# A hybrid layer: feed-forward blocks, retention and recurrent mixer, gated embedding

A Trainium2 kernel in Tile, and a series of changes to it. Each change is traced through the code, then its result is given.

The layer runs a feed-forward block, a mixer of retention and a chunked recurrence, a second feed-forward block and a gated embedding, with large products formed by `mm3` from operands split into high and low float32r parts. In the mixer, eight units (four column groups, two halves each) pass through `rw_inputs`, `rw_operands`, `substitution`, `doublings` and `rw_chunks`, each a Python generator. A loop over steps s = -1 to 7 advances these generators by rank and by a modelled `clock`, and fills gaps with the `z_fill` and `w_out` matmuls; the order of advances is the order in which instructions are traced. `substitution` inverts small triangular blocks on the Vector engine row by row, in the single-slot tiles `ilt`, `ix` and `it`, and `self.substituting` admits one unit at a time. Tile derives the semaphores and grants a slot at a tile's first write.

## The inputs

The reference program's inputs, by name, type and shape:

~~~text
x: float32 [1, 1024, 1024]
p: float32 [1, 1, 1024, 256]
ffn1_w_gu: float32 [1, 1024, 5632]
ffn1_w_down: float32 [1, 2816, 1024]
ln1_g: float32 [1, 1024]
ln1_b: float32 [1, 1024]
w_in: float32 [1, 1024, 3872]
ret_gn_g: float32 [1, 512]
ret_gn_b: float32 [1, 512]
rw_mu: float32 [1, 1824]
rw_w0: float32 [1, 512]
rw_w_up: float32 [1, 64, 512]
rw_a0: float32 [1, 512]
rw_a_up: float32 [1, 64, 512]
rw_g_up: float32 [1, 160, 512]
rw_k_k: float32 [1, 512]
rw_k_a: float32 [1, 512]
rw_r_k: float32 [1, 8, 64]
rw_gn_g: float32 [1, 512]
rw_gn_b: float32 [1, 512]
w_out: float32 [1, 1024, 1024]
ln2_g: float32 [1, 1024]
ln2_b: float32 [1, 1024]
ffn2_w_gu: float32 [1, 1024, 5632]
ffn2_w_down: float32 [1, 2816, 1024]
ln3_g: float32 [1, 1024]
ln3_b: float32 [1, 1024]
ple_w_proj: float32 [1, 256, 1024]
ple_w_gate: float32 [1, 1024, 1024]
ple_b_gate: float32 [1, 1024]
~~~

## The kernel

This version passes the check below. Parts that the changes do not touch are left out, as marked.

~~~python
import math
from contextlib import ExitStack
import concourse.bass as bass
import concourse.tile as tile
from concourse import mybir
F32 = mybir.dt.float32
F32R = mybir.dt.float32r
AF = mybir.ActivationFunctionType
ALU = mybir.AluOpType
AX = mybir.AxisListType
PSUM = bass.MemoryType.PSUM
DRAM = bass.MemoryType.DRAM
P = 128
S = 1024
D = 1024
KT = D // P
TT = S // P
FF = 2816
NF = FF // P
NJ = NF // 2
HALF = 512
ALPHA = 2.0 ** 0.25
LN_EPS = 1e-5
FILL = {s: 0.9 for s in range(-1, 8)}
class Layer:
    def __init__(self, tc, A, ctx):
        self.tc, self.nc, self.A, self.ctx = tc, tc.nc, A, ctx
        self.marks = {}
    def pool(self, name, bufs=1, **kw):
        return self.tc.tile_pool(name=name, bufs=bufs, **(kw if kw.get("space") == DRAM else dict(kw, reuse_waits="tile")))
    def setup(self):
        nc, ctx = self.nc, self.ctx
        self.cpool = ctx.enter_context(self.pool("consts"))
        self.ident = self.cpool.tile([P, P], F32, name="ident")
        nc.sync.dma_start(self.ident, self.A["c_ident"])
        self.dpool = ctx.enter_context(self.pool("spill", space=DRAM))
    def split(self, hi, lo, src, eng=None):
        self.last_split = self.nc.scalar.copy(hi, src).ins
        (eng or self.nc.vector).tensor_tensor(out=lo, in0=src, in1=hi, op=ALU.subtract)
    def load_split(self, src_ap, shape, tag, name, bufs, pool, rbufs, eng, queue):
        raw = pool.tile([P] + shape, F32, tag="wraw", name=f"raw_{name}", bufs=rbufs)
        queue.dma_start(raw, src_ap)
        hi = pool.tile([P] + shape, F32R, tag=f"{tag}h", name=f"hi_{name}", bufs=bufs)
        lo = pool.tile([P] + shape, F32R, tag=f"{tag}l", name=f"lo_{name}", bufs=bufs)
        self.split(hi, lo, raw, eng)
        return hi, lo
    def mm3(self, ps, a, b, first, last):
        mm = self.nc.tensor.matmul
        mm(ps, a[0], b[0], start=first, stop=False)
        mm(ps, a[0], b[1], start=False, stop=False)
        mm(ps, a[1], b[0], start=False, stop=last)
    def new_xT(self, name, ctxs):
        self.xlo = [ctxs[i].enter_context(self.pool(f"{name}l{i}", side="right")) for i in range(2)]
        self.xhi = ctxs[2].enter_context(self.pool(name + "h", side="right"))
        hi = self.xhi.tile([P, KT, S], F32R, tag="xTh", name=f"{name}h")
        lo = [self.xlo[k // 4].tile([P, S], F32R, tag=f"xTl{k}", name=f"{name}l{k}") for k in range(KT)]
        return [hi[:, k] for k in range(KT)], lo
    def transpose_half(self, tiles, h, xT, pool, ppool, gb, tags):
        nc = self.nc
        sl = slice(h * HALF, (h + 1) * HALF)
        for k in range(KT):
            ps = ppool.tile([P, HALF], F32, tag=tags[k % len(tags)], name=f"tp{self.uid()}", bufs=1)
            for j in range(4):
                nc.tensor.transpose(ps[:, j * P:(j + 1) * P], tiles[4 * h + j][:, k * P:(k + 1) * P], self.ident)
            t = self.tpe.pop() if self.tpe else pool.tile([P, HALF], F32, tag="tpe", name=f"tpe{self.uid()}", bufs=2)
# ... lines 66 to 69 left out
    def ffn_w(self, nm, src, j, part, pool, first=False):
        nc = self.nc
        V, G = nc.vector, nc.gpsimd
        W = {}
        def load(f):
            c0 = part * FF + f * P
            r = pool.tile([P, KT, P], F32, tag="wraw", name=f"{nm}w{part}_{f}", bufs=4)
            nc.sync.dma_start(r, src[:, c0:c0 + P].rearrange("(k p) f -> p k f", p=P))
            return r[:, 0:4], r[:, 4:8]
        def put(n, a, eng):
            W[n] = tuple(pool.tile([P, 4, P], F32R, tag=f"w{q}", name=f"{nm}{n}{q}{part}_{j}", bufs=9) for q in "hl")
            self.split(*W[n], a, eng)
# ... lines 82 to 90 left out
        S1 = pool.tile([P, 4, P], F32, tag="s", name=f"{nm}S1{part}_{j}", bufs=5)
# ... lines 92 to 102 left out
        yield
        if not first:
            put("S3", S3, G)
            put("S1", S1, G)
        last = [lambda: put("A22", A22, G), lambda: sub(S4, A12, S2) and put("S4", S4, V)]
        for e in reversed(last) if first else last:
            e()
            yield
    PRODUCTS = {1: ("A11", "B11"), 2: ("A12", "B21"), 3: ("S4", "B22"), 4: ("A22", "T4"), 5: ("S1", "T1"),
                6: ("S2", "T2"), 7: ("S3", "T3")}
    def down_blocks(self, nm, w_down, wt, f, pool):
        nc = self.nc
        b11, b12, b22, b21 = [pool.tile([P, HALF], F32, tag="s", name=f"{nm}tb{f}_{i}", bufs=5) for i in range(4)]
# ... lines 116 to 121 left out
    def ffn_up(self, nm, X, xp, pool, pp, load, pair, release, w_gu, hd, hooks, w_down, wt, gb=None):
        nc = self.nc
        V, G_ = nc.vector, nc.gpsimd
# ... lines 125 to 136 left out
        def matmuls(s, i):
            a, b = self.PRODUCTS[i]
            ps = pp.tile([P, HALF], F32, tag="m", name=f"{nm}m{s.nm}_{i}", bufs=6)
            for k in range(4):
                self.mm3(ps, (s.W[a][0][:, k], s.W[a][1][:, k]), (X[b][0][:, k], X[b][1][:, k]), k == 0, k == 3)
            return ps
        add = lambda out, a, b, eng=V: eng.tensor_tensor(out=out, in0=a, in1=b, op=ALU.add)
        def silu(s):
            if s.part == 0:
                self.marks[nm, s.nm] = nc.scalar.activation(s.V, s.V, AF.Silu).ins
        def product(s, i):
            ps, v = matmuls(s, i), s.V
            done = s.done
            if i == 1:
                s.p1 = s.ep.tile([P, HALF], F32, tag="p1", name=f"{nm}p1{s.nm}", bufs=2)
# ... lines 152 to 180 left out
        tmp = lambda: pool.tile([P, HALF], F32, tag="s", name=f"{nm}t{self.uid()}", bufs=5)
        part = lambda n, k: (X[n][0][:, k], X[n][1][:, k])
        sub = lambda eng, o, a, b: eng.tensor_tensor(out=o, in0=a, in1=b, op=ALU.subtract)
        def transposed(src, k):
            ps = pp.tile([P, HALF], F32, tag="tp", name=f"{nm}tp{self.uid()}", bufs=2)
            for i in range(4):
                nc.tensor.transpose(ps[:, i * P:(i + 1) * P], src[i][:, k * P:(k + 1) * P], self.ident)
            return ps
        def place(dst, src, k, k0):
            kk = slice(k0 + k, k0 + k + 1)
            nc.scalar.activation(dst, transposed(src, k), AF.Identity, bias=gb[1][:, kk], scale=gb[0][:, kk])
        def rows():
            def block(n, src):
                for k in range(4):
                    self.split(*part(n, k), transposed(src, k))
            def subs(eng, out, x, y):
                for o in zip(out, x, y):
                    sub(eng, *o)
# ... lines 199 to 223 left out
        def columns():
# ... lines 225 to 230 left out
            A, C = (xp.tile([P, 4, HALF], F32, tag="T4" + e, name=nm + "B" + e) for e in "lh")
# ... lines 232 to 239 left out
            B, D_ = zip(*[pair(k) for k in range(4)])
# ... lines 241 to 261 left out
            X["T4"] = tuple(xp.tile([P, 4, HALF], F32R, tag="T4" + e, name=nm + "T4" + e) for e in "hl")
# ... lines 263 to 265 left out
        with ExitStack() as c1, ExitStack() as c2:
# ... lines 267 to 289 left out
            def room():
                release(1)
                ep = c1.enter_context(self.pool(nm + "e"))
                GU = [ep.tile([P, 4, HALF], F32, tag=t, name=f"{nm}{t[0]}0") for t in ("Ga", "U")]
# ... lines 294 to 337 left out
            for j in range(1, NJ):
                G = (ep2, ep)[j % 2 == 0].tile([P, 4, HALF], F32, tag="Gab"[0] + "ba"[j % 2 == 0], name=f"{nm}G{j}")
                U = ep.tile([P, 4, HALF], F32, tag="U", name=f"{nm}U{j}")
# ... lines 341 to 343 left out
                    def done(c, G=G, U=U, j=j):
                        V.tensor_tensor(out=G[:, c], in0=G[:, c], in1=U[:, c], op=ALU.mult)
                        if c < 3:
                            nc.gpsimd.dma_start(hd[c, j], G[:, c])
# ... lines 348 to 355 left out
    def ffn_down(self, nm, hd, w_down, wt, x, gb, acc, pool, pp, s2, U, half0, transposed0, last):
        nc = self.nc
        V, G = nc.vector, nc.gpsimd
        sc = 0.5 / ALPHA
        q = [slice(0, HALF), slice(HALF, D)]
        new = lambda tag, f: pool.tile([P, HALF], F32, tag=f"{tag}_{f}", name=f"{nm}{tag}_{f}_{self.uid()}")
        rings = {t: [pool.tile([P, HALF], F32 if t in ("hr", "wr") else F32R, tag=t, name=f"{nm}{t}_{i}", bufs=n)
                     for i in range(n)] for t, n in (("wr", 3), ("hr", 3), ("hh", 4), ("hl", 4), ("vh", 4), ("vl", 4))}
        def ring(t, nm_):
            if rings[t]:
                return rings[t].pop(0)
            dt = F32 if t in ("hr", "wr") else F32R
            return pool.tile([P, HALF], dt, tag=t, name=f"{nm}{t}{nm_}", bufs=3 if dt == F32 else 4)
        rights = [new("s1", f) for f in range(NJ)]
        lefts = list(s2)
        LAST = 4
# ... lines 372 to 387 left out
        LEFT = {1: 0, 2: 2, 3: 6, 4: 1, 5: 3, 6: 4, 7: 5}
        def left(i, f):
            t = ring("hr", f"{i}_{f}") if i == 1 and f < 3 else take(lefts, "s2", "hr", i, f)
            nc.sync.dma_start(t, hd[LEFT[i], f])
            return t
        bank_tiles = lambda s, i: [pp.tile([P, HALF], F32, tag=f"q{s}{t}", name=f"{nm}q{s}{t}_{i}", bufs=1) for t in range(4)]
# ... lines 394 to 424 left out
        def add(b, h, n):
            for t in range(4):
                a = acc[4 * h + t][:, q[n]]
                V.scalar_tensor_tensor(out=a, in0=b[t], scalar=sc, in1=a, op0=ALU.mult, op1=ALU.add)
        def addU(h, n):
            for t in range(4):
                a = acc[4 * h + t][:, q[n]]
                V.tensor_tensor(out=a, in0=a, in1=U[:, t], op=ALU.add)
        def onU(b):
            for t in range(4):
                V.scalar_tensor_tensor(out=U[:, t], in0=b[t], scalar=sc, in1=U[:, t], op0=ALU.mult, op1=ALU.add)
        def load_acc(t):
            nc.sync.dma_start(acc[t], x[t * P:(t + 1) * P, :])
        def affine(t):
            V.tensor_tensor(out=acc[t], in0=acc[t], in1=gb[1][0], op=ALU.mult)
            V.tensor_tensor(out=acc[t], in0=acc[t], in1=gb[1][1], op=ALU.add)
# ... lines 441 to 447 left out
        def mid5(f):
            if f in (1, 2, 3, 4):
                load_acc(f - 1)
            if gb and f in (4, 6, 8, 10):
                affine((f - 4) // 2)
# ... lines 453 to 470 left out
    def uid(self):
        self._uid = getattr(self, "_uid", 0) + 1
        return self._uid
    def layer_norm_stats(self, t, x, out, pool, eps, on_vector=False):
        nc = self.nc
        both = pool.tile([P, 32], F32, tag="gst", name=f"lnst{t}", bufs=2)
# ... lines 477 to 488 left out
    def col(self, v):
        if not hasattr(self, "_cols"):
            self._cols = {}
        if v not in self._cols:
            t = self.cpool.tile([P, 1], F32, name=f"col{len(self._cols)}")
# ... lines 494 to 496 left out
    def affine_rows(self, nm, rows):
        for e, r in zip("gb", rows):
            self.nc.sync.dma_start(r, self.A[f"{nm}_{e}"].broadcast_to([P, D]))
# ... lines 500 to 506 left out
    def gb(self, nm):
        return [self.pc(n, 0, KT) for n in (f"{nm}_g", f"{nm}_b", f"n{nm}_b") if n in self.off]
    def load_params(self, pool, pp, after):
# ... lines 510 to 518 left out
        st = pool.tile([n, P], F32, name="prow")
        self.pcol = self.cpool.tile([P, n], F32, name="pcol")
# ... lines 521 to 527 left out
        ps = pp.tile([P, HALF], F32, tag="tp", name="parps", bufs=2)
        nc.tensor.transpose(ps[:, :n], st, self.ident[:n, :n])
        nc.vector.tensor_copy(self.pcol, ps[:, :n])
        d = self.cpool.tile([P, 56], F32, name="pder")
# ... lines 532 to 549 left out
    def pc(self, nm, i=0, n=1):
        o = self.off[nm]
        if isinstance(o, tuple):
            return self.pder[:, o[1] + i:o[1] + i + n]
        return self.pcol[:, o + i:o + i + n]
    def z_fill(self, x1T, zs, idx, cols):
        nc = self.nc
        KH = KT // 2
        todo = [(c0, kh) for c0 in cols for kh in range(2)]
        raws, parts = [], []
        def load(i):
# ... lines 561 to 563 left out
            raws.append(self.zp.tile([P, KH, P], F32, tag="wraw", name=f"raw_win{c0}_{kh}", bufs=2))
            (nc.scalar if i < 2 else nc.sync).dma_start(
                raws[i], self.A["w_in"][0][kh * KH * P:(kh + 1) * KH * P, c0:c0 + P].rearrange("(k p) f -> p k f", p=P))
        def split(i):
# ... lines 568 to 570 left out
            parts.append([self.zp.tile([P, KH, P], F32R, tag=f"wA{kh}{e}", name=f"win{c0}_{kh}{e}", bufs=1) for e in "hl"])
# ... lines 572 to 575 left out
        for i, (c0, kh) in enumerate(todo):
# ... lines 577 to 581 left out
            for h in range(2):
                sl = slice(h * HALF, (h + 1) * HALF)
                for k in range(KH):
                    kk = kh * KH + k
                    self.mm3(ps[h], (w[0][:, k], w[1][:, k]), (x1T[0][kk][:, sl], x1T[1][kk][:, sl]), kk == 0, kk == KT - 1)
                    if kh == 1 and k == KH - 1:
                        st = self.zp.tile([P, HALF], F32, tag="zst", name=f"zs{c0}_{h}", bufs=2)
# ... lines 589 to 593 left out
    def z_first(self, x1T, cols, dst, raw, slot, pool, pp):
        nc = self.nc
        KH = KT // 2
        todo = [(c0, kh) for c0 in cols for kh in range(2)]
        raws = {}
        W = {c0: [] for c0 in cols}
        def split(c0, kh):
            w = [slot(f"zf{c0}{kh}{e}").rearrange("p (k f) -> p k f", f=P) for e in "hl"]
            self.split(*w, raws[c0, kh], nc.gpsimd)
            W[c0].append(w)
# ... lines 604 to 615 left out
        for h in range(2):
            sl = slice(h * HALF, (h + 1) * HALF)
            for i, c0 in enumerate(cols):
                ps = pp.tile([P, HALF], F32, tag=f"qb{i}", name=f"zf{c0}_{h}p", bufs=1)
# ... lines 620 to 623 left out
                zst = pool.tile([P, HALF], F32, tag="hr", name=f"zfs{c0}_{h}", bufs=3)
                nc.vector.tensor_copy(zst, ps)
                nc.sync.dma_start(dst[i][:, sl], zst)
    def mixer_setup(self):
# ... lines 628 to 630 left out
        def const(nm, shape):
            t = c.tile([P] + shape, F32, name=nm)
            nc.sync.dma_start(t, A["c_" + nm])
            return t
        self.kdec = const("kdec", [8])
        self.ones = const("ones", [P])
        self.lvl = c.tile([P, 64], F32, name="lvl")
# ... lines 638 to 642 left out
        self.mask = c.tile([P, 3, P], U8, name="mask")
# ... lines 644 to 646 left out
        self.M1 = [c.tile([P, 8, P], F32, name=f"M1{i}") for i in range(2)]
        self.Xd = c.tile([P, 8, P], F32, name="Xd")
# ... lines 649 to 651 left out
        for i in range(4):
            t = c.tile([P, 3, P], F32, name=f"scz{i}")
# ... lines 654 to 656 left out
        self.rst = [c.tile([P, P], F32, name=f"rst{i}") for i in range(3)]
        self.wst = [c.tile([P, P], F32, name=f"wst{i}") for i in range(3)]
        for t in self.rst + self.wst:
            nc.gpsimd.memset(t, 0.0)
        self.lor = self.dpool.tile([P, S], F32, name="lor")
        self.gates = self.dpool.tile([4, P, S], F32, name="gates")
        self.bv = self.dpool.tile([4, P, S], F32, name="bv")
    RINGS = {"t": (4, 4 * (P + 1)), "c": (3, HALF), "r": (4, HALF)}
    def ring(self, r, nm, w=HALF):
        n, width = self.RINGS[r]
        return self.mb.tile([P, width], F32, tag=f"ring_{r}", name=nm, bufs=n)[:, :w]
    def load_z(self, nm, src, h):
        nc = self.nc
        z = self.mb.tile([P, HALF + 1], F32, tag="wz", name=nm, bufs=2)
# ... lines 671 to 676 left out
    def shift_mix(self, dst, z, mu, omu, tmp):
        nc = self.nc
        nc.scalar.activation(tmp, z[:, 1:], AF.Identity, scale=omu)
        nc.vector.scalar_tensor_tensor(out=dst, in0=z[:, 0:HALF], scalar=mu, in1=tmp, op0=ALU.mult, op1=ALU.add)
    def lora(self, zd, h):
        nc = self.nc
        sl = slice(h * HALF, (h + 1) * HALF)
        sg = []
        for i, (mu, omu) in enumerate(((self.pc("mu", 12), self.pc("omu", 12)), (self.pc("mu", 13), self.pc("omu", 13)),
                                       (self.pc("mu2"), self.pc("omu2")))):
            z = self.load_z(f"zl{i}_{h}", zd[i], h)
            t = self.ring("t", f"lt{i}_{h}")
            d = self.ring("t", f"ld{i}_{h}")
            self.shift_mix(d, z, mu, omu, t)
            if i == 0:
                nc.scalar.activation(d[0:64], d[0:64], AF.Tanh)
                nc.sync.dma_start(self.lor[:, sl], d)
            else:
                nc.scalar.activation(t, d, AF.Tanh, scale=0.5)
                nc.vector.tensor_scalar(out=d, in0=t, scalar1=0.5, scalar2=0.5, op0=ALU.mult, op1=ALU.add)
                sg.append(d)
        yield 6
        up = [self.mb.tile([P, HALF], F32, tag=t, name=f"gup{t}{h}", bufs=1) for t in ("zq", "zk")]
        nc.sync.dma_start(up[0], self.A["rw_g_up"][0][0:P])
        nc.gpsimd.memset(up[1][0:96], 0.0)
        nc.sync.dma_start(up[1][96:128], self.A["rw_g_up"][0][P:])
        for u in range(4):
            us = slice(u * P, (u + 1) * P)
            ps = self.ptile("sc", f"gps{u}_{h}", 2)
            for i in range(2):
                nc.tensor.matmul(ps, up[i][:, us], sg[i], start=i == 0, stop=i == 1)
            g = self.ring("c", f"gs{u}_{h}")
            nc.scalar.copy(g, ps)
            nc.sync.dma_start(self.gates[u][:, sl], g)
            yield 1
    def ptile(self, tag, nm, bufs):
        return self.mp.tile([P, HALF], F32, tag=tag, name=nm, bufs=bufs)
    def group_norm(self, yps, eps, nm, ring):
        nc = self.nc
        st = self.mb.tile([P, 4, 8], F32, tag="gst", name=f"gst{nm}", bufs=2)
# ... lines 717 to 729 left out
    def transposes(self, src, nm, tag="ta"):
        ps = self.ptile(tag, nm, 2)
        for c in range(4):
            self.nc.tensor.transpose(ps[:, c * P:(c + 1) * P], src[:, c * P:(c + 1) * P], self.ident)
        return ps
    def retention(self, u, h, zd, out):
# ... lines 736 to 740 left out
        rmask = mb.tile([P, 2, P], F32, tag="rmask", name=f"rmask{nm}", bufs=1)
        qdec = mb.tile([P, 1, P], F32, tag="qdec", name=f"qdec{nm}", bufs=1)
# ... lines 743 to 747 left out
        for t, x in (("q", q), ("k", k)):
            a = mb.tile([P, HALF], F32, tag=f"z{t}", name=f"z{t}{nm}", bufs=1)
# ... lines 750 to 762 left out
        vt = mb.tile([P, HALF], F32, tag="rvt", name=f"vt{nm}", bufs=1)
        nc.scalar.copy(vt, self.transposes(zv, f"vtp{nm}"))
        yield 4
        kd = mb.tile([P, HALF], F32, tag="rkd", name=f"kd{nm}", bufs=1)
# ... lines 767 to 770 left out
        sc = mb.tile([P, 2, 4, P], F32, tag="rsc", name=f"rsc{nm}", bufs=1)
# ... lines 772 to 827 left out
    def c4(x):
        return x.rearrange("p (c t) -> p c t", c=4)
    def rw_inputs(self, W, n, u, h, zd):
# ... lines 831 to 836 left out
        T = lambda tag, shape=[HALF], bufs=1: mb.tile([P] + shape, F32, tag=tag, name=f"{tag}{nm}", bufs=bufs)
        tmp = lambda n, wd=HALF: self.ring("t", f"{n}{nm}", wd)
        lor = tmp("lor0")
        nc.sync.dma_start(lor, self.lor[:, sl])
        up = T("lorw", [P])
        nc.sync.dma_start(up[0:64], self.A["rw_w_up"][0][:, us])
        nc.sync.dma_start(up[64:128], self.A["rw_a_up"][0][:, us])
        m = []
        for i, t in enumerate("krv"):
# ... lines 846 to 848 left out
            self.shift_mix(x, z, self.pc("mu", 4 * j + u), self.pc("omu", 4 * j + u), tmp(f"sm{t}"))
            m.append(x)
        k, r, v = m
        yield 4
        ps = self.ptile("ta", f"wp{nm}", 2)
        nc.tensor.matmul(ps, up[0:64], lor[0:64], start=True, stop=True)
        ps2 = self.ptile("ta", f"ap{nm}", 2)
        nc.tensor.matmul(ps2, up[64:128], lor[64:128], start=True, stop=True)
        th = tmp("wth")
        nc.scalar.activation(th, ps, AF.Tanh, bias=self.pc("hw0", u), scale=0.5)
# ... lines 859 to 885 left out
        for c in range(4):
            nc.tensor.matmul(ps[:, 2 * c:2 * c + 2], sq[:, c * P:(c + 1) * P], self.ones[:, 0:P:64], start=True, stop=True)
        rn = T("rn", [2, 8], 2)
        nc.scalar.activation(rn[:, 0], ps[:, 0:8], AF.Sqrt)
        nc.vector.tensor_scalar(out=rn[:, 0], in0=rn[:, 0], scalar1=1e-12, scalar2=None, op0=ALU.max)
        nc.vector.reciprocal(rn[:, 1], rn[:, 0])
        rb = tmp("rb")
# ... lines 893 to 901 left out
        ps = self.ptile("ta", f"bnp{nm}", 2)
        nc.tensor.matmul(ps, self.ones, rk, start=True, stop=True)
        nc.vector.tensor_tensor(out=rk, in0=v, in1=ps, op=ALU.mult)
        nc.sync.dma_start(self.bv[u][:, sl], rk)
        w.r, w.k, w.v, w.kk, w.ath = r, k, v, kk, ath
        W[n] = w
    def rw_operands(self, w):
        nc, mb, nm, c4 = self.nc, self.mb, w.nm, self.c4
        T = lambda tag, shape=[HALF], bufs=2: mb.tile([P] + shape, F32, tag=tag, name=f"{tag}{nm}", bufs=bufs)
# ... lines 911 to 918 left out
        for c in range(4):
            for e in range(2):
                rr = slice(64 * e, 64 * e + 64)
                nc.tensor.matmul(ps[e][:, c * P:(c + 1) * P], w.bb[rr, c * P:(c + 1) * P], w.ar[rr, c, 0], start=True, stop=True)
        for e in range(2):
            nc.vector.copy_predicated(w.M1[:, 4 * e:4 * e + 4], self.mask[:, 0:1].broadcast_to([P, 4, P]),
                                      ps[e].rearrange("p (i t) -> p i t", i=4))
        while self.substituting:
            yield 1
        self.spawn(self.substitution(w), 0)
# ... lines 929 to 932 left out
        for t, x in (("vt", w.v), ("bt", w.bb), ("kt", w.kp)):
            yield 2
            o = T("w" + t)
            nc.scalar.copy(o, self.transposes(x, f"{t}p{nm}"))
            toks.append(o)
        w.vt, w.bt, w.kt = toks
        yield 0
    def substitution(self, w):
        nc, mb, nm = self.nc, self.mb, w.nm
        B = 32
        self.substituting = True
        scr = self.dpool.tile([P, 8, P], F32, tag="scr", name=f"scr{nm}", bufs=2)
        nc.sync.dma_start(scr, w.M1)
        lt = mb.tile([B, B, B], F32, tag="ilt", name=f"ilt{nm}", bufs=1)
        for b in range(4):
            bs = slice(B * b, B * b + B)
            nc.sync.dma_start(lt[8 * b:8 * b + 8], scr[bs, :, bs].rearrange("i s j -> s i j"))
        yield 6
        x = mb.tile([B, B, B], F32, tag="ix", name=f"ix{nm}", bufs=1)
        nc.gpsimd.memset(x, 0.0)
        nc.gpsimd.memset(x.rearrange("p i j -> p (i j)")[:, 0:B * B:B + 1], 1.0)
        for j in range(B - 1):
            n, c = B - 1 - j, j + 1
            t = mb.tile([B, B * B // 4], F32, tag="it", name=f"it{nm}{j}", bufs=1)
            t = t[:, 0:n * c].rearrange("p (i c) -> p i c", c=c)
            nc.vector.tensor_tensor(out=t, in0=lt[:, j, j + 1:].unsqueeze(2).broadcast_to([B, n, c]),
                              in1=x[:, j:j + 1, 0:c].broadcast_to([B, n, c]), op=ALU.mult)
            nc.vector.tensor_tensor(out=x[:, j + 1:, 0:c], in0=x[:, j + 1:, 0:c], in1=t, op=ALU.add)
            yield 1.1
        w.scr2 = self.dpool.tile([4, 8, B, B], F32, tag="scr2", name=f"scs{nm}", bufs=2)
        nc.sync.dma_start(w.scr2.rearrange("b s i j -> (b s) i j"), x)
        w.inverse = True
        self.substituting = False
    def doublings(self, w):
        nc, mb, nm = self.nc, self.mb, w.nm
        B = 32
        for b in range(4):
            bs = slice(B * b, B * b + B)
            nc.sync.dma_start(self.Xd[bs, :, bs], w.scr2[b].rearrange("s i j -> i s j"))
        XT = mb.tile([P, 8, P], F32, tag="XT", name=f"XT{nm}", bufs=1)
        nc.vector.transpose(XT.rearrange("p s t -> p (s t)"), self.Xd.rearrange("p s t -> p (s t)"))
        X64 = mb.tile([64, 8, 64], F32, tag="X64", name=f"X64{nm}", bufs=1)
        lo, hi = slice(0, 64), slice(64, 128)
        i8 = lambda x: x.rearrange("p (i t) -> p i t", i=8)
        diagonal = [(r, i) for i in range(8) for r in (lo, hi)]
        yield 8
        ps = self.ptile("sc", f"i1{nm}", 2)
        for r, i in diagonal:
            nc.tensor.matmul(ps[r, 64 * i:64 * i + 64], w.M1[r, i, r], self.Xd[r, i, r], start=True, stop=True)
        pm = mb.tile([P, 8, 64], F32, tag="ipm", name=f"ipm{nm}", bufs=2)
        nc.vector.tensor_tensor(out=pm, in0=i8(ps), in1=self.lvl.unsqueeze(1).broadcast_to([P, 8, 64]), op=ALU.mult)
        yield 2
        ps = self.ptile("sc", f"i2{nm}", 2)
        for i in range(8):
            nc.tensor.matmul(ps[lo, 64 * i:64 * i + 64], XT[lo, i, lo], pm[lo, i], start=True, stop=True)
        nc.vector.tensor_tensor(out=X64, in0=i8(ps[lo]), in1=self.Xd[lo, :, lo], op=ALU.add)
        ps = self.ptile("sc", f"i3{nm}", 2)
        for r, i in diagonal:
            nc.tensor.matmul(ps[r, 64 * i:64 * i + 64], pm[r, i], XT[r, i, r], start=True, stop=True)
        for r in (lo, hi):
            nc.vector.tensor_tensor(out=XT[r, :, r], in0=i8(ps[r]), in1=XT[r, :, r], op=ALU.add)
        yield 2
        ps = self.ptile("sc", f"i4{nm}", 2)
        for i in range(8):
            nc.tensor.matmul(ps[hi, 64 * i:64 * i + 64], w.M1[lo, i, hi], X64[lo, i], start=True, stop=True)
        pm = mb.tile([P, 8, 64], F32, tag="ipm", name=f"ipn{nm}", bufs=2)
        nc.scalar.copy(pm[hi], i8(ps[hi]))
        yield 2
        ps = self.ptile("sc", f"i5{nm}", 2)
        for i in range(8):
            nc.tensor.matmul(ps[lo, 64 * i:64 * i + 64], pm[hi, i], XT[hi, i, hi], start=True, stop=True)
        nc.scalar.copy(XT[lo, :, hi], i8(ps[lo]))
        w.XT = XT
        yield 0
    def rw_scores(self, w, c):
# ... lines 1008 to 1010 left out
        for e in range(2):
            rr = slice(64 * e, 64 * e + 64)
            nc.tensor.matmul(ps[e][:, 0:2 * P], w.kp[rr, cs], ar[rr, c].rearrange("p a t -> p (a t)"), start=True, stop=True)
        for e in range(2):
            rr = slice(64 * e, 64 * e + 64)
            nc.tensor.matmul(ps[e][:, 2 * P:3 * P], w.bb[rr, cs], ar[rr, c, 1], start=True, stop=True)
        E = []
        for e in range(2):
            z = self.sc[self.sci % 4]
            self.sci += 1
            nc.vector.copy_predicated(z, self.mask, ps[e][:, 0:3 * P].rearrange("p (a t) -> p a t", a=3))
            E.append(z)
        return E
    def rw_chunks(self, w, out):
        nc, mb, nm, u, h = self.nc, self.mb, w.nm, w.u, w.h
        ar, vt, bt, kt, XT, fe = w.ar, w.vt, w.bt, w.kt, w.XT, w.fe
        E = self.rw_scores(w, 0)
        while not self.tail_done:
            yield 1
        yr = self.ring("c", f"yr{nm}")
        yield 2.2
        for c in range(4):
            cs = slice(c * P, (c + 1) * P)
            first = h == 0 and c == 0
            st = self.wst[(4 * h + c) % 3]
            nx = self.wst[(4 * h + c + 1) % 3]
            if h == 1 and c == 0:
                for e in range(2):
                    rr = slice(64 * e, 64 * e + 64)
                    nc.vector.tensor_scalar(out=st[rr, rr], in0=st[rr, rr], scalar1=w.fm[rr, 0:1], scalar2=None, op0=ALU.mult)
            ch = self.ptile("ch", f"ch{nm}{c}", 2)
            Y = 3 * P
            if not first:
                nc.tensor.matmul(ch[:, 0:P], ar[:, c, 0], st, start=True, stop=False)
            for e in range(2):
                vs = slice(c * P + 64 * e, c * P + 64 * e + 64)
                nc.tensor.matmul(ch[:, 64 * e:64 * e + 64], E[e][:, 0], vt[:, vs], start=first, stop=first or e == 1)
            rhs = mb.tile([P, P], F32, tag="rhs", name=f"rhs{nm}{c}", bufs=2)
            nc.scalar.copy(rhs, ch[:, 0:P])
            yield 1.3
            for e in range(2):
                es = slice(64 * e, 64 * e + 64)
                nc.tensor.matmul(ch[:, P + 64 * e:P + 64 * e + 64], XT[:, 4 * e + c], rhs[:, es], start=True, stop=True)
            sa = mb.tile([P, P], F32, tag="sa", name=f"sa{nm}{c}", bufs=2)
            nc.scalar.copy(sa, ch[:, P:2 * P])
            F = self.rw_scores(w, c + 1) if c < 3 else None
            yield 1.3
            if not (h == 1 and c == 3):
                nc.tensor.matmul(ch[:, 2 * P:3 * P], kt[:, cs], vt[:, cs], start=True, stop=False)
                nc.tensor.matmul(ch[:, 2 * P:3 * P], bt[:, cs], sa, start=False, stop=True)
                for e in range(2):
# ... lines 1062 to 1065 left out
                    else:
                        sf = mb.tile([P, 64], F32, tag="sf", name=f"sf{nm}{c}{e}", bufs=2)
                        nc.gpsimd.tensor_scalar(out=sf[rr], in0=st[rr, rr], scalar1=fe[rr, c:c + 1], scalar2=None, op0=ALU.mult)
                        nc.vector.scalar_tensor_tensor(out=nx[rr, rr], in0=ps, scalar=fe[rr, c:c + 1], in1=sf[rr],
                                                       op0=ALU.mult, op1=ALU.add)
            if not first:
                nc.tensor.matmul(ch[:, Y:], ar[:, c, 1], st, start=True, stop=False)
            for e in range(2):
                vs = slice(c * P + 64 * e, c * P + 64 * e + 64)
                es = slice(Y + 64 * e, Y + 64 * e + 64)
                nc.tensor.matmul(ch[:, es], E[e][:, 1], vt[:, vs], start=first, stop=False)
                nc.tensor.matmul(ch[:, es], E[e][:, 2], sa[:, 64 * e:64 * e + 64], start=False, stop=first or e == 1)
            nc.scalar.copy(yr[:, cs], ch[:, Y:])
            E = F
            yield 1.5
        self.tail_done = False
        self.spawn(self.rw_tail(w, yr, out), 0)
    def rw_tail(self, w, yr, out):
        nc, nm, u, h = self.nc, w.nm, w.u, w.h
# ... lines 1085 to 1096 left out
        nc.sync.dma_start(out[:, sl], t)
        self.tail_done = True
        self.mixed_done.add((4 + u, h))
        yield 0
    def w_out_raw(self, nm):
        tag, bufs = self.wo_tags[0]
        self.wo_tags = self.wo_tags[1:] + self.wo_tags[:1]
        return self.zp.tile([P, HALF], F32, tag=tag, name=nm, bufs=bufs)
# ... lines 1105 to 1111 left out
    def w_out_fill(self, blocks, mixed):
        nc = self.nc
        m, w = {}, {}
        def operands(b):
            if b >= len(blocks):
                return
            ks, h, n = blocks[b]
            if (ks, h) not in m:
                m[ks, h] = [self.w_out_operand(0, i, h, mixed[k][:, h * HALF:(h + 1) * HALF]) for i, k in enumerate(ks)]
            if (ks, n) not in w:
                w[ks, n] = [self.w_out_operand(1, i, n, self.A["w_out"][0][k * P:(k + 1) * P, n * HALF:(n + 1) * HALF])
                            for i, k in enumerate(ks)]
        operands(0)
        yield 6
        for b, (ks, h, n) in enumerate(blocks):
            while b + 1 < len(blocks) and not all((k, blocks[b + 1][1]) in self.mixed_done for k in blocks[b + 1][0]):
                yield 1
            operands(b + 1)
            for t in range(4):
                self.w_out_tile(ks, h, n, t, m[ks, h], w[ks, n])
# ... lines 1132 to 1141 left out
    Z_FIRST = (2048 + 1536, 2048 + 1664, 2048 + 1696)
    def mixer(self, x1T, zs, mixed, x1, normalise):
# ... lines 1144 to 1146 left out
        with self.pool("zp") as zp, self.pool("mc") as mc, self.pool("mb") as mb, self.pool("mp", space=PSUM) as mp:
            self.zp, self.mc, self.mb, self.mp = zp, mc, mb, mp
            RWC = lambda u: [RW0 + 512 * i + P * u for i in (1, 0, 2)]
            RTC = lambda u: [512 * i + P * u for i in range(4)]
# ... lines 1151 to 1153 left out
            units = [(n // 2, n % 2) for n in range(8)]
            self.zdone, self.mixed_done = set(), set()
            self.tail_done, self.hold, self.substituting = True, False, False
            W = {}
            traced = nc.cur_bb.bb.instructions
            LOG = True
            begin = seen = len(traced)
            clock = spent = debt = 0.0
            extra = []
            self.spawn = lambda g, rank: extra.append([rank, g, clock])
            self.sc = None
            def w_out():
                self.xacc = [self.xlo[t // 4].tile([P, D], F32, tag=f"xTl{t}", name=f"xacc{t}") for t in range(TT)]
                self.mw = self.xhi.tile([P, KT, S], F32R, tag="xTh", name="mw")
# ... lines 1168 to 1170 left out
                yield from self.w_out_fill([(ks, h, n) for ks in ((4, 0), (5, 1), (6, 2), (7, 3)) for h in range(2)
                                            for n in range(2)][:14], mixed)
            def filler():
                yield from self.z_fill(x1T, zs, idx, fill)
                yield from w_out()
            def advance(g):
                nonlocal seen, clock
                wait = next(g, None)
                used = 0.0
                for i in traced[seen:]:
                    if i.engine == mybir.EngineType.PE:
                        cols = math.prod(n for _, n in i.outs[0].ap[1:])
                        if i.ins[0].dtype == F32R:
                            used += 0.45 * cols
                        elif i.is_transpose:
                            used += 0.85 * cols
                        else:
                            small = i.ins[0].ap[0][1] == 64 and cols == 64
                            used += 2 * max(0.85 * cols, 58 if small else 112)
                seen = len(traced)
                used /= 1000
                clock += used
                return wait, used
            fg, fready = filler(), 0.0
            log = {}
            def step_fill():
                nonlocal fg, fready
                wait, used = advance(fg)
                log["f"] = round(log.get("f", 0) + used, 1)
                if wait is None:
                    fg = None
                else:
                    fready = clock + wait
                return used
            def inputs(n):
                u, h = units[n]
                while not all(c in self.zdone for c in RWC(u)):
                    yield None
                yield from self.rw_inputs(W, n, u, h, [z(RW0 + 512 * i + P * u) for i in range(3)])
            def operands(n):
                yield from self.rw_operands(W[n])
            def recurrence(n):
                while not getattr(W[n], "inverse", False):
                    yield 1
                yield from self.doublings(W[n])
                yield from self.rw_chunks(W[n], mixed[4 + units[n][0]])
            def retention(n):
                u, h = units[n]
                while not all(c in self.zdone for c in RTC(u)):
                    yield None
                yield from self.retention(u, h, [z(c) for c in RTC(u)], mixed[u])
                self.mixed_done.add((u, h))
            def chain(*gs):
                for g in gs:
                    yield from g()
            lor = [z(c) for c in first]
            self.mixer_setup()
            for s in range(-1, 8):
                threads, extra[:] = list(extra), []
                rest = [t[1] for t in threads]
                if s == -1:
                    threads.append([1, chain(lambda: self.lora(lor, 0), lambda: inputs(0), lambda: operands(0),
                                             lambda: self.lora(lor, 1), lambda: inputs(1)), clock])
                else:
                    threads.append([0, recurrence(s), clock])
                    threads.append([2, retention(s), clock])
                    if s + 1 < 8:
                        threads.append([1, chain(lambda: operands(s + 1), *([lambda: inputs(s + 2)] if s + 2 < 8 else [])), clock])
                share = FILL[s]
                debt = 0.0
                main = [t[1] for t in threads if t[1] not in rest]
                while any(t[1] in main for t in threads):
                    threads += extra
                    extra.clear()
                    able = [t for t in threads if t[2] <= clock and not (self.hold and t[0] == 1)]
                    if fg and (fready <= clock and (not able or debt > 0)):
                        debt -= step_fill()
                        continue
                    if not able:
                        nxt = [t[2] for t in threads if not (self.hold and t[0] == 1)] + ([fready] if fg else [])
                        clock = max(clock, min(nxt)) + 1e-6
                        continue
                    t = min(able, key=lambda t: t[0])
                    wait, used = advance(t[1])
                    log[t[0]] = round(log.get(t[0], 0) + used, 1)
                    debt += used * share
                    if wait is None and t[1].gi_frame is None:
                        threads.remove(t)
                    else:
                        if wait is None and fg:
                            debt = max(debt, 0.1)
                        t[2] = clock + (wait or 0.0)
                extra += threads
                if LOG: print("step", s, "%.1f" % clock, "filler left", fg is not None, len(self.zdone), len(self.mixed_done), log)
            while fg:
                step_fill()
            for g in [t[1] for t in extra]:
# ... lines 1268 to 1270 left out
            for i in traced[begin:]:
                if i.engine == mybir.EngineType.PE:
                    if prev is not None:
                        self.tc.add_manual_dep(i, prev.name, mybir.DependencyInfo(
# ... lines 1275 to 1282 left out
    def ple(self, xT, acc, pool, pp, slots, finish, out):
        nc, A = self.nc, self.A
        KP = 2
# ... lines 1286 to 1289 left out
        raws = lambda name: pool.tile([P, HALF], F32, tag="wr", name=name, bufs=3)
        short = lambda name: pool.tile([P, HALF], F32, tag="hr", name=name, bufs=3)
        wg, wp = {}, {}
        def load(d, key, src, slot, eng):
            raw = raws(f"plw{key}")
            nc.sync.dma_start(raw, src)
            d[key] = [slot(f"plw{key}{e}") for e in "hl"]
            self.split(*d[key], raw, eng)
        def gate(n, slot, eng):
            for k in range(KT):
                load(wg, ("g", n, k), A["ple_w_gate"][0][k * P:(k + 1) * P, halves[n]], slot, eng)
        def proj(n, slot, eng):
            for k in range(KP):
                load(wp, ("p", n, k), A["ple_w_proj"][0][k * P:(k + 1) * P, halves[n]], slot, eng)
        pT = {}
        def embed(h, slot, bank):
            pT[h] = [[slot(f"p{h}{e}{k}") for k in range(KP)] for e in "hl"]
            for i in range(4):
# ... lines 1308 to 1312 left out
                ps = pp.tile([P, HALF], F32, tag=f"q{bank}{i}", name=f"pTp{h}{i}", bufs=1)
# ... lines 1314 to 1318 left out
        def split(i):
            d, key = (wg, ("g", 0, i)) if i < KT else (wp, ("p", 0, i - KT))
            d[key] = [early(f"plw{i}{e}") for e in "hl"]
            self.split(*d[key], ahead[i], nc.gpsimd)
        for f in range(NJ):
            if f < KT + KP:
                src, r = (A["ple_w_gate"], f) if f < KT else (A["ple_w_proj"], f - KT)
                ahead.append(first(f"plr{f}", F32))
                nc.sync.dma_start(ahead[f], src[0][r * P:(r + 1) * P, halves[0]])
            if f % 2:
# ... lines 1329 to 1337 left out
        def group(h, n):
            for t in range(4):
                ts = slice(t * P, (t + 1) * P)
                xs = slice(h * HALF + t * P, h * HALF + (t + 1) * P)
                pg = pp.tile([P, HALF], F32, tag=f"qb{t}", name=f"pg{h}_{n}_{t}", bufs=1)
                for k in range(KT):
                    self.mm3(pg, (xT[0][k][:, xs], xT[1][k][:, xs]), wg["g", n, k], k == 0, k == KT - 1)
                pj = pp.tile([P, HALF], F32, tag=f"qa{t}", name=f"pj{h}_{n}_{t}", bufs=1)
# ... lines 1346 to 1348 left out
                nc.vector.tensor_tensor(out=g, in0=pg, in1=bg[n], op=ALU.add)
                self.gated = nc.scalar.activation(g, g, AF.Sigmoid).ins
                nc.vector.tensor_tensor(out=g, in0=g, in1=pj, op=ALU.mult)
                nc.vector.tensor_tensor(out=g, in0=g, in1=acc[4 * h + t][:, halves[n]], op=ALU.add)
# ... lines 1353 to 1367 left out
def hybrid_layer(tc, A):
    with ExitStack() as ctx:
        L = Layer(tc, A, ctx)
# ... lines 1371 to 1373 left out
        mixed = L.dpool.tile([KT, P, S], F32, name="mixed")
        x1 = L.dpool.tile([S, D], F32, name="x1")
        x2 = L.dpool.tile([S, D], F32, name="x2")
        zs = L.dpool.tile([31, P, S], F32, name="zs")
        hd = L.dpool.tile([7, NJ, P, HALF], F32, name="hd")
        wt = L.dpool.tile([4, NJ, P, HALF], F32, name="wt")
        rows = lambda ap, t: ap[t * P:(t + 1) * P, :]
        def up(nm, w_gu, w_down, load, pair, release, gb=None):
            with L.pool(nm + "x") as xp, L.pool(nm + "p", space=PSUM) as pp:
                X = {n: tuple(xp.tile([P, 4, HALF], F32R, tag=n + e, name=nm + n + e) for e in "hl")
# ... lines 1384 to 1387 left out
        def down(nm, ln, w_down, x, xln, xT, fp, ap, dst, more):
            acc = [ap.tile([P, D], F32, tag=f"acc{t}", name=f"{nm}acc{t}") for t in range(TT)]
            with L.pool(nm + "dp", space=PSUM) as pp:
                def stats(h):
                    for t in range(4 * h, 4 * h + 4):
                        L.layer_norm_stats(f"{ln}{t}", acc[t], acc[t], fp, eps)
                tr = lambda h, s: L.transpose_half(acc, h, xT, fp, pp, L.gb(ln), [f"q{s}{i}" for i in range(4)])
                s2 = [fp.tile([P, HALF], F32, tag=f"s2_{f}", name=f"{nm}s2_{f}") for f in range(NJ)]
                U = fp.tile([P, 4, HALF], F32, tag="U", name=f"{nm}U")
                gb = [fp.tile([P, D], F32, tag=f"ln{e}r", name=f"{nm}{e}r") for e in "gb"]
                L.tpe = [fp.tile([P, HALF], F32, tag="tpe", name=f"{nm}tpe{i}", bufs=2) for i in range(2)]
                def finish(h):
                    L.affine(acc, gbr[0], h)
                    if dst is not None:
                        for t in range(4 * h, 4 * h + 4):
                            nc.gpsimd.dma_start(rows(dst, t), acc[t])
                def slots(tags):
                    tags = iter(tags)
                    four = []
                    def slot(name, dt=F32R):
# ... lines 1408 to 1410 left out
                        if tag == "U":
                            u = fp.tile([P, 4, HALF], dt, tag="U", name=f"{nm}{name}")
# ... lines 1413 to 1415 left out
                        return fp.tile([P, HALF], dt, tag=tag, name=f"{nm}{name}", bufs=n)
# ... lines 1417 to 1423 left out
                if xln:
                    gb = [fp.tile([P, D], F32, tag=f"ln{e}r", name=f"{nm}{e}r2") for e in "gb"]
# ... lines 1426 to 1429 left out
        def pair(pool, tag):
            t = pool.tile([P, D], F32, tag=tag, name=f"pair{L.uid()}")
            return t[:, 0:HALF], t[:, HALF:]
# ... lines 1433 to 1435 left out
        def load1(h, n, xp):
            if n == 2:
                return
            if n == 0:
                xt[h] = [xin[h].tile([P, D], F32, tag=f"x{t}", name=f"x{t}") for t in range(4 * h, 4 * h + 4)]
# ... lines 1441 to 1455 left out
        def normalise2(h, pool):
            for t in range(4 * h, 4 * h + 4):
                L.layer_norm_stats(f"ln2{t}", L.xacc[t], L.xacc[t], pool, eps, h == 1)
# ... lines 1459 to 1469 left out
        def more2(acc, fp, pp, slots, finish):
            return L.ple(x3T, acc, fp, pp, slots, finish, A["out"][0])
# ... lines 1472 to 1494 left out
_INS = ['x', 'p', 'ffn1_w_gu', 'ffn1_w_down', 'ln1_g', 'ln1_b', 'w_in', 'ret_gn_g', 'ret_gn_b', 'rw_mu',
# ... lines 1496 to 1498 left out
def kernel(**inputs):
# ... lines 1500 to 1506 left out
    for n, a in named.items():
        arrays[f"in_{n}"] = a
        A[n] = nc.dram_tensor(f"in_{n}", a.shape, mybir.dt.from_np(a.dtype), kind="ExternalInput").ap()
    A["out"] = nc.dram_tensor("out_0", (1, S, D), F32, kind="ExternalOutput").ap()
# ... lines 1511 to 1515 left out
~~~

## The check

Each version is built for the chip and then run in the instruction-level simulator with its race detector on. The run must end, and the outputs must be finite and agree with the reference within bounds. A version can fail by a data race (a PSUM bank conflict among them), a semaphore race, a deadlock, NaN or inf, wrong values, a read of memory that it has not written, or a refusal by the build. The simulator fills memory that was never written with NaN and refuses most reads of bytes that still belong to an earlier tile. Tile gives a tile its slot at its first write; tiles of one tag take their slots in the order in which the code first writes them, while other ready work may be reordered; a deadlock over slots is found when the kernel is built.

## Change 1, to the kernel above

This one passes the check and is taken as given; a later change starts from it.

~~~diff
--- before.py
+++ after.py
@@ -1196,7 +1196,6 @@
             def step_fill():
                 nonlocal fg, fready
                 wait, used = advance(fg)
-                log["f"] = round(log.get("f", 0) + used, 1)
                 if wait is None:
                     fg = None
                 else:
~~~

## Change 2, to the kernel above

~~~diff
--- before.py
+++ after.py
@@ -923,9 +923,7 @@
         for e in range(2):
             nc.vector.copy_predicated(w.M1[:, 4 * e:4 * e + 4], self.mask[:, 0:1].broadcast_to([P, 4, P]),
                                       ps[e].rearrange("p (i t) -> p i t", i=4))
-        while self.substituting:
-            yield 1
-        self.spawn(self.substitution(w), 0)
+        self.spawn(self.substitution(w), 1)
         nc.gpsimd.tensor_tensor(out=w.ar[:, :, 1], in0=c4(w.r), in1=w.eP[:, :, 1:], op=ALU.mult)
         w.kp = T("kp")
         nc.gpsimd.tensor_tensor(out=c4(w.kp), in0=c4(w.k), in1=w.eM, op=ALU.mult)
@@ -940,7 +938,6 @@
     def substitution(self, w):
         nc, mb, nm = self.nc, self.mb, w.nm
         B = 32
-        self.substituting = True
         scr = self.dpool.tile([P, 8, P], F32, tag="scr", name=f"scr{nm}", bufs=2)
         nc.sync.dma_start(scr, w.M1)
         lt = mb.tile([B, B, B], F32, tag="ilt", name=f"ilt{nm}", bufs=1)
@@ -962,7 +959,6 @@
         w.scr2 = self.dpool.tile([4, 8, B, B], F32, tag="scr2", name=f"scs{nm}", bufs=2)
         nc.sync.dma_start(w.scr2.rearrange("b s i j -> (b s) i j"), x)
         w.inverse = True
-        self.substituting = False
     def doublings(self, w):
         nc, mb, nm = self.nc, self.mb, w.nm
         B = 32
@@ -1153,7 +1149,7 @@
             z = lambda c: zs[idx[c]]
             units = [(n // 2, n % 2) for n in range(8)]
             self.zdone, self.mixed_done = set(), set()
-            self.tail_done, self.hold, self.substituting = True, False, False
+            self.tail_done, self.hold = True, False
             W = {}
             traced = nc.cur_bb.bb.instructions
             LOG = True
@@ -1180,15 +1176,8 @@
                 for i in traced[seen:]:
                     if i.engine == mybir.EngineType.PE:
                         cols = math.prod(n for _, n in i.outs[0].ap[1:])
-                        if i.ins[0].dtype == F32R:
-                            used += 0.45 * cols
-                        elif i.is_transpose:
-                            used += 0.85 * cols
-                        else:
-                            small = i.ins[0].ap[0][1] == 64 and cols == 64
-                            used += 2 * max(0.85 * cols, 58 if small else 112)
+                        used += cols * (0.44 if i.ins[0].dtype == F32R else 0.85) / 1000 + 0.003
                 seen = len(traced)
-                used /= 1000
                 clock += used
                 return wait, used
             fg, fready = filler(), 0.0
~~~

The change removes the `self.substituting` flag and its wait, spawns `substitution` at rank 1 instead of 0, and simplifies the matmul cost in `advance`. Two things are to be checked: whether one unit's `substitution` finishes with the single-slot `ilt`, `ix` and `it` before another's first writes them, and whether rank-1 `substitution` still reaches `w.inverse = True` when `self.hold` is set.

`rw_operands` now spawns `substitution` with no loop in front of it. Each `substitution` gives up its turn 32 times, for 6 + 31 × 1.1 = 40.1 of `clock`. At rank 1 it comes behind `recurrence`, and `min` takes the first of equal rank, so it also comes behind the chain that spawned it, which stands earlier in `threads`. It is not in `main`, so `extra += threads` carries it into the next step. There the following unit's `operands` takes turns in the gaps between rows and spawns a second one.

Row 0 of unit n+1 is thus traced between rows of unit n. Its `it` tile goes first for the only `it` slot, but its write reads `lt` and `x`, which wait for the one `ilt` and one `ix` slot. Unit n holds both until row 30 and the `scr2` DMA, and its remaining rows need later `it` tiles. The circle is closed.

`self.hold` only skips rank-1 turns; a skipped generator stays in `threads` with `w.inverse` still ahead. That place can alter trace order but leaves the slot circle standing.

Verdict: it deadlocks.

Result: the version deadlocked.

~~~text
DeadlockException: Deadlock detected!
Tile xacc0_11383 (needed by I-11392, InstDMACopy from kernel.py::1166) is waiting for a slot of tag 'xTl0' of pool 'x1Tl0' (bufs=1); all of that tag's slots are held by x1Tl0_3698.
Tile xacc1_11384 (needed by I-11393, InstDMACopy from kernel.py::1166) is waiting for a slot of tag 'xTl1' of pool 'x1Tl0' (bufs=1); all of that tag's slots are held by x1Tl1_3699.
Tile xacc2_11385 (needed by I-11394, InstDMACopy from kernel.py::1166) is waiting for a slot of tag 'xTl2' of pool 'x1Tl0' (bufs=1); all of that tag's slots are held by x1Tl2_3700.
Tile xacc3_11386 (needed by I-11395, InstDMACopy from kernel.py::1166) is waiting for a slot of tag 'xTl3' of pool 'x1Tl0' (bufs=1); all of that tag's slots are held by x1Tl3_3701.
[cut]
~~~

## Change 3, on top of change 1

~~~diff
--- before.py
+++ after.py
@@ -21,7 +21,7 @@
 HALF = 512
 ALPHA = 2.0 ** 0.25
 LN_EPS = 1e-5
-FILL = {s: 0.9 for s in range(-1, 8)}
+SHARE = 0.75
 class Layer:
     def __init__(self, tc, A, ctx):
         self.tc, self.nc, self.A, self.ctx = tc, tc.nc, A, ctx
@@ -940,7 +940,6 @@
     def substitution(self, w):
         nc, mb, nm = self.nc, self.mb, w.nm
         B = 32
-        self.substituting = True
         scr = self.dpool.tile([P, 8, P], F32, tag="scr", name=f"scr{nm}", bufs=2)
         nc.sync.dma_start(scr, w.M1)
         lt = mb.tile([B, B, B], F32, tag="ilt", name=f"ilt{nm}", bufs=1)
@@ -1156,7 +1155,6 @@
             self.tail_done, self.hold, self.substituting = True, False, False
             W = {}
             traced = nc.cur_bb.bb.instructions
-            LOG = True
             begin = seen = len(traced)
             clock = spent = debt = 0.0
             extra = []
@@ -1192,7 +1190,6 @@
                 clock += used
                 return wait, used
             fg, fready = filler(), 0.0
-            log = {}
             def step_fill():
                 nonlocal fg, fready
                 wait, used = advance(fg)
@@ -1228,14 +1225,14 @@
                 threads, extra[:] = list(extra), []
                 rest = [t[1] for t in threads]
                 if s == -1:
-                    threads.append([1, chain(lambda: self.lora(lor, 0), lambda: inputs(0), lambda: operands(0),
-                                             lambda: self.lora(lor, 1), lambda: inputs(1)), clock])
+                    threads.append([1, chain(lambda: self.lora(lor, 0), lambda: self.lora(lor, 1), lambda: inputs(0),
+                                             lambda: operands(0)), clock])
                 else:
                     threads.append([0, recurrence(s), clock])
                     threads.append([2, retention(s), clock])
                     if s + 1 < 8:
-                        threads.append([1, chain(lambda: operands(s + 1), *([lambda: inputs(s + 2)] if s + 2 < 8 else [])), clock])
-                share = FILL[s]
+                        threads.append([1, chain(*([lambda: inputs(1)] if s == 0 else []), lambda: operands(s + 1),
+                                                 *([lambda: inputs(s + 2)] if s + 2 < 8 else [])), clock])
                 debt = 0.0
                 main = [t[1] for t in threads if t[1] not in rest]
                 while any(t[1] in main for t in threads):
@@ -1251,8 +1248,7 @@
                         continue
                     t = min(able, key=lambda t: t[0])
                     wait, used = advance(t[1])
-                    log[t[0]] = round(log.get(t[0], 0) + used, 1)
-                    debt += used * share
+                    debt += used * SHARE
                     if wait is None and t[1].gi_frame is None:
                         threads.remove(t)
                     else:
@@ -1260,7 +1256,6 @@
                             debt = max(debt, 0.1)
                         t[2] = clock + (wait or 0.0)
                 extra += threads
-                if LOG: print("step", s, "%.1f" % clock, "filler left", fg is not None, len(self.zdone), len(self.mixed_done), log)
             while fg:
                 step_fill()
             for g in [t[1] for t in extra]:
~~~

The change stops setting `self.substituting`, uses one `SHARE` of 0.75, drops the logging, runs both `lora` halves first and moves `inputs(1)` into step 0. Two things are to be checked: whether two units' `substitution` generators never interleave their writes of single-slot `ilt`, `ix` and `it`, and whether `inputs(1)` fills `W[1]` before `operands(1)` reads it without overwriting tiles still in use.

`self.substituting` is given False in `mixer` and False again at the end of `substitution`, and no line gives it True, so `while self.substituting:` never yields. After spawning unit 0's `substitution`, `operands(0)` has waits of 2, 2, 2 and 0 printed and ends step -1. The spawned generator needs 6 + 31 × 1.1 = 40.1 and is carried into step 0. There `recurrence(0)` only polls for `inverse`, and the rank-1 chain runs `inputs(1)`, whose columns `inputs(0)` already found in `zdone`, then `operands(1)`, which spawns unit 1's `substitution` among unit 0's rows.

Unit 1's row 0 comes before unit 0's next row for the single `it` slot. It reads unit 1's `lt` and `x`, which wait for the single `ilt` and `ix` slots. Unit 0 keeps those through row 30, and its remaining rows queue for `it` behind unit 1. Nothing can move.

`inputs(1)` and `operands(1)` follow each other in one chain, and `W[n] = w` ends `rw_inputs`, so `W[1]` exists when read. `vt`, `bt`, `kt` and `kp` have two slots, so unit 1's need not wait for unit 0's. The second place holds; the first deadlocks.

Verdict: it deadlocks.

Result: the version deadlocked.

~~~text
DeadlockException: Deadlock detected!
Tile xacc0_11657 (needed by I-11666, InstDMACopy from kernel.py::1168) is waiting for a slot of tag 'xTl0' of pool 'x1Tl0' (bufs=1); all of that tag's slots are held by x1Tl0_3698.
Tile xacc1_11658 (needed by I-11667, InstDMACopy from kernel.py::1168) is waiting for a slot of tag 'xTl1' of pool 'x1Tl0' (bufs=1); all of that tag's slots are held by x1Tl1_3699.
Tile xacc2_11659 (needed by I-11668, InstDMACopy from kernel.py::1168) is waiting for a slot of tag 'xTl2' of pool 'x1Tl0' (bufs=1); all of that tag's slots are held by x1Tl2_3700.
Tile xacc3_11660 (needed by I-11669, InstDMACopy from kernel.py::1168) is waiting for a slot of tag 'xTl3' of pool 'x1Tl0' (bufs=1); all of that tag's slots are held by x1Tl3_3701.
[cut]
~~~

## Change 4, to the kernel above

~~~diff
--- before.py
+++ after.py
@@ -940,7 +940,6 @@
     def substitution(self, w):
         nc, mb, nm = self.nc, self.mb, w.nm
         B = 32
-        self.substituting = True
         scr = self.dpool.tile([P, 8, P], F32, tag="scr", name=f"scr{nm}", bufs=2)
         nc.sync.dma_start(scr, w.M1)
         lt = mb.tile([B, B, B], F32, tag="ilt", name=f"ilt{nm}", bufs=1)
~~~

The change deletes `self.substituting = True` at the start of `substitution`, leaving the wait in `rw_operands` and the later reset in place. Two things are to be checked: whether a unit's `substitution` is traced to its end before the next one first writes single-slot `ilt`, `ix` and `it`, and whether `scr` and `scr2` keep each unit's data until its last reader.

The flag is now only ever given False: in `mixer`, and at the end of `substitution`. `while self.substituting:` in `rw_operands` never yields. A `substitution` gives up its turn 32 times, for 6 + 31 × 1.1 = 40.1 of `clock`. A step ends when the generators in `main` are done; a spawned one is not among them, and `extra += threads` carries it on. In the next step the following unit's `operands` takes turns in the gaps between rows and spawns its own `substitution`.

So row 0 of unit n+1 is traced before a later row of unit n. Its `it` tile must be written first in the one `it` slot. That write reads `lt` and `x` of unit n+1, which wait for the one `ilt` and the one `ix` slot. Unit n holds these until its row 30 and the `scr2` DMA, and its remaining rows need `it` tiles queued behind unit n+1's. Each waits for the other.

`scr` and `scr2` are DRAM tiles of `dpool`, with `bufs=2` each. `scr` is read in the turn that writes it, and `scr2` of unit n by `doublings` in step n, before unit n+2 is spawned in step n+1. This place holds.

Verdict: it deadlocks.

Result: the version deadlocked.

~~~text
DeadlockException: Deadlock detected!
Tile xacc0_11560 (needed by I-11569, InstDMACopy from kernel.py::1169) is waiting for a slot of tag 'xTl0' of pool 'x1Tl0' (bufs=1); all of that tag's slots are held by x1Tl0_3698.
Tile xacc1_11561 (needed by I-11570, InstDMACopy from kernel.py::1169) is waiting for a slot of tag 'xTl1' of pool 'x1Tl0' (bufs=1); all of that tag's slots are held by x1Tl1_3699.
Tile xacc2_11562 (needed by I-11571, InstDMACopy from kernel.py::1169) is waiting for a slot of tag 'xTl2' of pool 'x1Tl0' (bufs=1); all of that tag's slots are held by x1Tl2_3700.
Tile xacc3_11563 (needed by I-11572, InstDMACopy from kernel.py::1169) is waiting for a slot of tag 'xTl3' of pool 'x1Tl0' (bufs=1); all of that tag's slots are held by x1Tl3_3701.
[cut]
~~~
